# Two-layer block: sparse attention, gated recurrence, mixture of experts, adaptive gates

A Trainium2 kernel in Tile, and a series of changes to it. Each change is traced through the code, then its result is given.

The kernel runs 512 tokens of width 1024 through an attention mixer and a recurrent mixer, each followed by a 16-expert mixture, with modulation vectors and gates computed from a condition vector. `ada_parts` returns six pairs of a weight load and a product for each layer and step; `in_turn` issues the loads ahead of the products and interleaves them with other work. In `attend`, generators for scores and values are advanced against each other: TensorE forms scores, VectorE and ScalarE do the softmax, and TensorE transposes the probabilities and multiplies them by the values. Many of the weights pass through a two-slot `ring`, matrix products through PSUM tags `mm`, `tp` and `acc`, and each phase opens its own SBUF pool. Dependencies tracked on every tile's reads and writes order the engines and the DMAs, and a slot is reused only after all accesses to its earlier tile.

## The inputs

The reference program's inputs, by name, type and shape:

~~~text
x: float32 [1, 512, 1024]
c: float32 [1, 1024]
ada_w: float32 [2, 2, 1024, 3072]
ada_b: float32 [2, 2, 3072]
norm_g: float32 [2, 2, 1024]
rel_bias: float32 [32, 16]
nsa_w_in: float32 [1, 1024, 2608]
nsa_q_gain: float32 [1, 64]
nsa_k_gain: float32 [1, 3, 64]
nsa_cmp_pe: float32 [1, 2, 32, 64]
nsa_cmp_w1: float32 [1, 2, 2048, 64]
nsa_cmp_w2: float32 [1, 2, 64, 64]
nsa_w_out: float32 [1, 1024, 1024]
hgrn_w_in: float32 [1, 1024, 4096]
hgrn_lower_bounds: float32 [2, 1024]
hgrn_out_gain: float32 [1, 128]
hgrn_w_out: float32 [1, 1024, 1024]
moe_router_group: float32 [2, 1024, 4]
moe_router_expert: float32 [2, 1024, 16]
moe_w1: float32 [2, 16, 1024, 512]
moe_w3: float32 [2, 16, 1024, 512]
moe_w2: float32 [2, 16, 512, 1024]
~~~

## The kernel

This version passes the check below. Parts that the changes do not touch are left out, as marked.

~~~python
import math
from contextlib import ExitStack
import concourse.bass as bass
import concourse.tile as tile
from concourse import mybir
from concourse.masks import make_identity
from concourse._compat import with_exitstack
F32 = mybir.dt.float32
F32R = mybir.dt.float32r
BF16 = mybir.dt.bfloat16
I32 = mybir.dt.int32
AF = mybir.ActivationFunctionType
ALU = mybir.AluOpType
AX = mybir.AxisListType
T = 512
D = 1024
NT = T // 128
NK = D // 128
HEADS = 16
GROUPS = 4
DH = 64
NSA_IN = 2608
EPS = 1e-6
NEG = -1.0e30
TBW = 912
TBL = 1040
RING = 2
RINGB = 4
PINNED = 2
CAPS = [128] * 3 + [96] * 7 + [64] * 6
OFFS = [sum(CAPS[:i]) for i in range(16)]
SLOTS = sum(CAPS)
SPILL = 1536
HG_RATIO = 1.3
PBUFS = 6
AHEAD = 2
BLOCKS = {128: [(0, 64), (64, 64)], 96: [(0, 64), (64, 32)], 64: [(0, 64)]}
@with_exitstack
def kernel_body(ctx: ExitStack, tc: tile.TileContext, I, out, dbg=None, upto="all"):
    nc = tc.nc
    dbg = dbg or {}
    const = ctx.enter_context(tc.tile_pool(name="const", bufs=1))
    ring = ctx.enter_context(tc.tile_pool(name="ring", bufs=RING))
    small = ctx.enter_context(tc.tile_pool(name="small", bufs=4))
    dram = ctx.enter_context(tc.tile_pool(name="dram", bufs=1, space=bass.MemoryType.DRAM))
    psum = ctx.enter_context(tc.tile_pool(name="psum", bufs=1, space=bass.MemoryType.PSUM))
    def sb(name, side="left", bufs=1):
        return tc.tile_pool(name=name, bufs=bufs, side=side, reuse_waits="tile")
    def mm_ps(name):
        return psum.tile([128, 512], F32, tag="mm", bufs=3, name=name)
    def tp_ps(name):
        return psum.tile([128, 512], F32, tag="tp", bufs=3, name=name)
    def acc_ps(name):
        return psum.tile([128, 512], F32, tag="acc", bufs=2, name=name)
    def dump(name, ap, rows=slice(None)):
        if name in dbg:
            nc.sync.dma_start(out=dbg[name][rows], in_=ap)
    def load_w(src, pool=ring):
        w = pool.tile([128, 8, 512], F32, tag="w", name="w")
        nc.sync.dma_start(out=w, in_=src)
        return w
    x_in = I["x"].rearrange("o t d -> (o t) d")
    x2d = dram.tile([T, D], F32, name="x2d")
    yd = dram.tile([SLOTS + SPILL, D], F32, name="yd")
    xnd = dram.tile([T, D], F32, name="xnd")
    ident = const.tile([128, 128], F32, name="ident")
    make_identity(nc, ident)
    mhalf = const.tile([128, 1], F32, name="mhalf")
    nc.gpsimd.memset(mhalf, -0.5)
    last = CST["tri"][0]
    cst = const.tile([128, last], F32, name="cst")
    nc.scalar.dma_start(out=cst, in_=I["shape_consts"][:, 0:last])
    def cs(name):
        a, n = CST[name]
        return cst[:, a:a + n]
    tri = const.tile([128, 128], BF16, name="tri")
    ones = const.tile([128, 128], BF16, name="ones")
    nc.gpsimd.memset(ones, 1.0)
    def sigmoid_exp(dst, src):
        nc.scalar.activation(dst, src, AF.Exp, scale=-1.0)
        nc.vector.tensor_scalar(dst, dst, 1.0, None, op0=ALU.add)
        nc.vector.reciprocal(dst, dst)
    with sb("init") as init:
        trif = init.tile([128, 128], F32, name="trif")
        nc.scalar.dma_start(out=trif, in_=I["shape_consts"][:, last:last + 128])
        nc.vector.tensor_copy(tri, trif)
        vecs = init.tile([128, 128], F32, name="vecs")
        nc.scalar.dma_start(out=vecs[0:96], in_=I["ada_b"].rearrange("l s (k p) -> (l s k) p", p=128))
        nc.scalar.dma_start(out=vecs[96:128], in_=I["norm_g"].rearrange("l s (k p) -> (l s k) p", p=128))
        c8 = init.tile([8, 128], F32, name="c8")
        nc.scalar.dma_start(out=c8, in_=I["c"].rearrange("o (k p) -> (o k) p", p=128))
        gbias = const.tile([128, 4, 2, 128], F32, name="gbias")
        nc.gpsimd.memset(gbias, 0.0)
        for g in range(4):
            nc.scalar.dma_start(
                out=gbias[32 * g:32 * g + 1],
                in_=bass.AP(tensor=I["ada_b"].tensor, offset=I["ada_b"].offset + 2 * D + 128 * g,
                            ap=[[1, 1], [3 * D, 4], [512, 2], [1, 128]]))
        cols_ps = tp_ps("cols_ps")
        nc.tensor.transpose(cols_ps[:, 0:128], vecs, ident)
        cols = const.tile([128, 128], F32, name="cols")
        nc.vector.tensor_copy(cols, cols_ps[:, 0:128])
        c8s = init.tile([8, 128], F32, name="c8s")
        sigmoid_exp(c8s, c8)
        nc.vector.tensor_mul(c8s, c8s, c8)
        cond_ps = tp_ps("cond_ps")
        nc.tensor.transpose(cond_ps[:, 0:8], c8s, ident[0:8, 0:8])
        cond = const.tile([128, 8], F32, name="cond")
        nc.vector.tensor_copy(cond, cond_ps[:, 0:8])
    mods = {}
    gates = {}
    def ada_parts(l, s):
        aw = I["ada_w"][l, s]
        mod = const.tile([128, 16], F32, name=f"mod{l}{s}")
        gg = const.tile([128, 2, 128], F32, name=f"gg{l}{s}")
        mods[l, s] = mod
        gates[l, s] = gg
        def load(t, wpool):
            return load_w(aw[:, 512 * t:512 * t + 512].rearrange("(k p) n -> p k n", p=128), wpool)
        def part(t, w):
            ps = mm_ps("ada_ps")
            for k in range(NK):
                for g in range(4):
                    nc.tensor.matmul(ps[32 * g:32 * g + 32, 0:128], cond[:, k:k + 1].to_broadcast([128, 32]),
                                     w[:, k, 128 * g:128 * g + 128], start=(k == 0), stop=(k == NK - 1))
            if t >= 4:
                nc.vector.tensor_add(gg[:, t - 4], ps[:, 0:128], gbias[:, 2 * l + s, t - 4])
                return
            row = small.tile([128, 128], F32, tag="adarow", bufs=2, name="adarow")
            nc.vector.tensor_copy(row, ps[:, 0:128])
            tp = tp_ps("ada_tp")
            nc.tensor.transpose(tp[:, 0:128], row, ident)
            b0 = (2 * l + s) * 24 + 4 * t
            m4 = mod[:, 4 * t:4 * t + 4]
            nc.vector.tensor_add(m4, tp[:, 0:128:32], cols[:, b0:b0 + 4])
            if t >= 2:
                g0 = 96 + (2 * l + s) * 8 + 4 * (t - 2)
                nc.vector.scalar_tensor_tensor(m4, m4, 1.0, cols[:, g0:g0 + 4], op0=ALU.add, op1=ALU.mult)
        return [(lambda wpool=ring, t=t: load(t, wpool), lambda w, t=t: part(t, w)) for t in range(6)]
    def in_turn(parts, ahead, wpool=ring):
        q = []
        for load, part in parts:
            q.append((part, load(wpool)))
            if len(q) > ahead:
                part, w = q.pop(0)
                part(w)
            yield
# ... lines 148 to 150 left out
    def gate_tokens(pool, gg):
        gb = pool.tile([128, D], F32, tag="gateb", bufs=1, name="gateb")
        for t in range(2):
            ps = tp_ps("gate_ps")
            for g in range(4):
                nc.tensor.matmul(ps[:, 128 * g:128 * g + 128],
                                 ident[:, 32 * g:32 * g + 1].to_broadcast([128, 128]),
                                 gg[:, t, :], start=True, stop=True)
            nc.vector.tensor_copy(gb[:, 512 * t:512 * t + 512], ps)
        return gb
    def rms_rows(dst, src, n):
        ss = small.tile([128, 1], F32, tag="ss", name="ss")
        nc.scalar.activation(dst, src, AF.Square, accum_out=ss)
        nc.vector.tensor_scalar(ss, ss, 1.0 / n, EPS, op0=ALU.mult, op1=ALU.add)
        rs = small.tile([128, 1], F32, tag="rs", name="rs")
        nc.gpsimd.tensor_tensor(rs, ss, mhalf, op=ALU.pow)
        nc.vector.tensor_scalar(dst, src, rs, None, op0=ALU.mult)
        return rs
    def norm_T(pool, work, mod, load, before=None):
        hi = pool.tile([128, NK, T], F32R, name="hThi")
        lo = pool.tile([128, NK, T], F32R, name="hTlo")
        xn = work.tile([128, NT, D], F32, name="xn")
# ... lines 173 to 177 left out
        for i, (half, k) in enumerate(blocks):
# ... lines 179 to 186 left out
            hf = work.tile([128, 2, 256], F32, tag="hf", bufs=3, name="hf")
# ... lines 188 to 194 left out
    def run(g):
        for _ in g:
            pass
    def chain(*gens):
        for g in gens:
            yield from g
    def merge(main, other, ratio):
        due = 0.0
        for _ in main:
            due += ratio
            while due >= 1:
                due -= 1
                next(other, None)
            yield
    def split_k(pool, w, k, scale=None, bufs=9):
        a = pool.tile([128, 512], F32R, tag="whi", bufs=bufs, name="whi")
        b = pool.tile([128, 512], F32R, tag="wlo", bufs=bufs, name="wlo")
        if scale is None:
            nc.scalar.activation(a, w[:, k], AF.Copy)
            nc.vector.tensor_sub(b, w[:, k], a.bitcast(F32))
        else:
            nc.scalar.activation(a, w[:, k], AF.Copy, scale=scale)
            nc.vector.scalar_tensor_tensor(b, w[:, k], scale, a.bitcast(F32), op0=ALU.mult, op1=ALU.subtract)
        return a, b
# ... lines 219 to 255 left out
    def out_proj(pool, ot, wts, gate_b, src, xs, consume, scale=None):
        hl, late = [], None
        ws = [split_k(pool, wts[0], k, scale) for k in range(NK)]
        for nh in range(2):
            nxt = []
            cs = slice(512 * nh, 512 * nh + 512)
            for t in range(NT):
                ts = slice(128 * t, 128 * t + 128)
                if nh == 0:
                    nc.scalar.dma_start(out=xs[t], in_=src[ts])
                    a = pool.tile([128, NK, 128], F32R, tag="ohi", bufs=4, name="ohi")
                    b = pool.tile([128, NK, 128], F32R, tag="olo", bufs=4, name="olo")
# ... lines 268 to 282 left out
                y = pool.tile([128, 512], F32, tag="yres", bufs=2, name="yres")
# ... lines 284 to 289 left out
    def nsa(l, load, src, m, ada0, fill):
        win = I["nsa_w_in"][0]
        with ExitStack() as st:
            with ExitStack() as s2:
                ot, wts = nsa_heads(l, load, win, st, s2, ada0, fill)
            dump("ot", ot)
            mix_out(l, m, ot, wts, src)
    def nsa_heads(l, load, win, outer, st, ada0, fill):
        pool = st.enter_context(sb("nsa"))
        G = pool.tile([128, NT, 48], F32, name="G")
        kcT = pool.tile([128, 2, 128], F32R, name="kcT")
        vcp = pool.tile([128, HEADS, DH], F32, name="vcp")
        gkq = pool.tile([128, 3, DH], F32, name="gkq")
        tabd = dram.tile([HEADS, TBL], F32, name="tabd")
        def load_cols(c0, step, n):
            w = ring.tile([128, 8, 512], F32, tag="w", name="w")
            for j in range(512 // n):
                c = c0 + step * j
                nc.sync.dma_start(out=w[:, :, n * j:n * j + n],
                                  in_=win[:, c:c + n].rearrange("(k p) n -> p k n", p=128))
            return w
        split = ExitStack()
        wsp = split.enter_context(sb("wsplit", side="right"))
        with sb("first") as wk, sb("adaw", bufs=2) as aw:
# ... lines 314 to 317 left out
            def before(q):
                if q == 0:
                    wkvc.append(load_cols(1024, 512, 512))
                for i in (2 * q, 2 * q + 1):
                    ada0[i][1](early[i])
# ... lines 323 to 325 left out
            oh = wk.tile([33, TBL], F32, name="oh")
            nc.scalar.dma_start(out=oh, in_=I["bias_onehot"])
            rb = wk.tile([33, HEADS], F32, name="rb")
            nc.gpsimd.memset(rb, NEG)
            nc.scalar.dma_start(out=rb[0:32], in_=I["rel_bias"])
            qg = wk.tile([128, DH], F32, name="qg")
# ... lines 332 to 337 left out
            tabs = wk.tile([HEADS, TBL], F32, name="tabs")
# ... lines 339 to 345 left out
        def rms_heads(wk, ps, nb, nh):
            m = nb * nh
            sq = wk.tile([128, 512], F32, tag="sq", bufs=1, name="sq")
            nc.scalar.activation(sq[:, :m * DH].rearrange("p (b c) -> p b c", b=nb), ps, AF.Square)
            ss = small.tile([128, 8], F32, tag="ss8", name="ss8")
# ... lines 351 to 353 left out
            rs = small.tile([128, 8], F32, tag="rs8", name="rs8")
            nc.gpsimd.tensor_tensor(rs[:, :m], ss[:, :m], mhalf.to_broadcast([128, m]), op=ALU.pow)
            n = wk.tile([128, 8, DH], F32, tag="qn", bufs=2, name="qn")
# ... lines 357 to 361 left out
        def khl_of(wk, n, nh, gain):
# ... lines 363 to 366 left out
            khl = wk.tile([128, nh * 3 * DH], F32R, tag=f"khl{nh}", bufs=1, name="khl")
# ... lines 368 to 372 left out
        def half_tiles(half, qkv, wk):
# ... lines 374 to 378 left out
                def late():
                    for v in range(2):
                        tp = tp_ps("k_tp")
                        for j in range(4):
                            nc.tensor.transpose(tp[:, 128 * j:128 * j + 128], khl[:, j, DH * v:DH * v + 128], ident)
                        o, a = kT[:, v, :, :, 128 * t:128 * t + 128], tp.rearrange("p (b g q) -> p b g q", b=2, g=2)
                        if v:
                            nc.vector.tensor_copy(o, a)
                        else:
                            nc.scalar.activation(o, a, AF.Copy)
                return late
            def q_done(t, ps):
                n = rms_heads(wk, ps[:, None, :], 1, 8)
                qhl = wk.tile([128, 8, 2 * DH], F32R, tag="hl", bufs=1, name="qhl")
# ... lines 393 to 411 left out
        def compress(cp, wk, kv, x2, w1, w2):
# ... lines 413 to 433 left out
            hpe = cp.tile([128, 1], F32, name="hpe")
            nc.vector.tensor_copy(hpe, hp[:, 128:129])
            hid = cp.tile([128, 128], F32, name="hid")
            sg = wk.tile([128, 512], F32, tag="sq", bufs=1, name="sg")[:, 0:128]
# ... lines 438 to 459 left out
        def branch_gates(cp, wk, wg):
            hi, lo = h
            ga = cp.tile([128, 8, 48], F32R, name="wghi")
            gb = cp.tile([128, 8, 48], F32R, name="wglo")
# ... lines 464 to 472 left out
            g0 = wk.tile([128, 512], F32, tag="sq", bufs=1, name="g0")[0:48]
# ... lines 474 to 483 left out
        def qkv_tiles(qp):
            return (qp.tile([128, 2, 2, 2, T], F32R, name="kT"), qp.tile([128, NT, 2, 2, DH], F32, name="V"),
                    qp.tile([128, 8, T], F32R, name="qT"))
        ot = wts = None
        for half in range(2):
            with sb("qkv") as qp:
# ... lines 490 to 492 left out
                with sb("proj") as wk:
                    if half == 0:
                        with sb("cmp") as cp:
                            kv = cp.tile([128, NT, 512], F32, name="kv")
# ... lines 497 to 499 left out
                            w1 = cp.tile([128, 2, 16, DH], F32, name="cw1")
# ... lines 501 to 503 left out
                            w2 = cp.tile([128, 128], F32, name="cw2")
# ... lines 505 to 508 left out
                            pe = wk.tile([128, 512], F32, tag="sq", bufs=1, name="cpe")[0:32, 0:128]
                            nc.scalar.dma_start(out=pe,
                                                in_=I["nsa_cmp_pe"][0].rearrange("j (c r) d -> (j c) (r d)", r=2))
                            wg = cp.tile([128, 8, 48], F32, name="wg")
                            nc.scalar.dma_start(out=wg, in_=win[:, 2560:2608].rearrange("(k p) n -> p k n", p=128))
                            x2 = cp.tile([128, 2, 5, 264], F32, name="x2")
# ... lines 515 to 519 left out
                            pep = tp_ps("pe_ps")
                            nc.tensor.transpose(pep[:, 0:32], pe, ident[0:32, 0:32])
                            nc.vector.tensor_copy(x2[:, :, 4, 0:16], pep[:, 0:32].rearrange("p (j c) -> p j c", j=2))
                            run(merge(chain(branch_gates(cp, wk, wg), compress(cp, wk, kv, x2, w1, w2)), s, 1.2))
                            run(s)
                    else:
                        zero = wk.tile([128, D], F32, name="zero")
                        nc.gpsimd.memset(zero, 0.0)
                        for r in range(SLOTS, SLOTS + SPILL, 128):
                            nc.gpsimd.dma_start(out=yd[r:r + 128], in_=zero)
                        run(proj_stream(wsp, h, half_tiles(1, qkv, wk)))
                split.close()
                if half == 0:
                    ot = outer.enter_context(sb("ot", side="right")).tile([128, 8, T], F32, name="ot")
                with sb("attn") as at:
                    n = (len(fill) + 1) // 2 if half == 0 else len(fill)
                    part = [fill.pop(0) for _ in range(n)]
                    attend(at, half, qkv, kcT, vcp, G, tabd, ot, in_turn(part, 1), n)
                    if half == 1:
                        wts = out_weights(I["nsa_w_out"][0])
        return ot, wts
    def attend(at, half, qkv, kcT, vcp, G, tabd, ot, other, todo):
        kT, V, qT = qkv
        offs = [0, 128, 384, 768]
        tbs, pcts, ready, ops = {}, {}, {}, {}
        def load_tb(hd):
            tb = at.tile([128, TBW], F32, tag="tb", bufs=5, name="tb")
            nc.scalar.dma_start(out=tb, in_=bass.AP(tensor=tabd.tensor, offset=tabd.offset + hd * TBL,
                                                    ap=[[1, 128], [1, TBW]]))
            tbs[hd] = tb
        def compressed(g):
            sp = mm_ps("sc_ps")
            for hh in range(4):
                hl = 4 * (g % 2) + hh
                for t in range(NT):
                    o = sp[:, 128 * hh + 32 * t:128 * hh + 32 * t + 32]
                    for v in range(2):
                        nc.tensor.matmul(o, qT[:, hl, 128 * t:128 * t + 128], kcT[:, v, 32 * g:32 * g + 32],
                                         start=(v == 0), stop=(v == 1))
            yield
            sc = at.tile([128, 4, NT, 32], F32, tag="sc", bufs=1, name="sc")
            for hh in range(4):
                tb = tbs[4 * g + hh]
                nc.vector.tensor_add(sc[:, hh], sp[:, 128 * hh:128 * hh + 128].rearrange("p (t n) -> p t n", t=4),
                                     bass.AP(tensor=tb.tensor, offset=tb.offset + 415,
                                             ap=[tb.ap[0], [-128, 4], [16, 32]]))
            s16 = sc.rearrange("p h t n -> p (h t) n")
            mx = small.tile([128, 16], F32, tag="cmx", bufs=2, name="cmx")
            nc.vector.tensor_reduce(out=mx, in_=s16, op=ALU.max, axis=AX.X)
            nc.vector.tensor_scalar(mx, mx, 0.1 * NEG, None, op0=ALU.max)
            yield
            nc.vector.tensor_sub(s16, s16, mx[:, :, None].to_broadcast([128, 16, 32]))
            nc.scalar.activation(s16, s16, AF.Exp)
            yield
            z = small.tile([128, 16], F32, tag="cz", bufs=2, name="cz")
            nc.vector.tensor_reduce(out=z, in_=s16, op=ALU.add, axis=AX.X)
            nc.vector.tensor_scalar(z, z, 1e-30, None, op0=ALU.max)
            nc.vector.reciprocal(z, z)
            z4 = z.rearrange("p (h t) -> p h t", h=4)
            nc.vector.tensor_mul(z4, z4, G[:, :, 12 * g:12 * g + 12:3].rearrange("p t h -> p h t"))
            pc = at.tile([128, NT, 4, 32], F32, tag="pc", bufs=1, name="pc")
            for hh in range(4):
                nc.vector.tensor_mul(pc[:, :, hh, :], sc[:, hh],
                                     z[:, 4 * hh:4 * hh + 4, None].to_broadcast([128, 4, 32]))
# ... lines 584 to 586 left out
            for t in range(NT):
                nc.tensor.transpose(tp[:, 128 * t:128 * t + 128], pc[:, t].rearrange("p h n -> p (h n)"), ident)
            pct = at.tile([128, T], F32, tag="pct", bufs=2, name="pct")
# ... lines 590 to 592 left out
        def scores(pair, br):
            hd = 2 * pair
            gl = (hd // 4) % 2
            Ps = [at.tile([128, 1280], F32, tag="P", bufs=PBUFS, name="P") for _ in range(2)]
            nm = small.tile([128, 8], F32, tag="nm", bufs=4, name="nm")
            z = small.tile([128, 8], F32, tag="z", bufs=4, name="z")
            for t in (3, 2, 1, 0):
                n = 128 * (t + 1)
                for j in range(2):
                    sp = mm_ps("s_ps")
                    for v in range(2):
                        nc.tensor.matmul(sp[:, :n], qT[:, (hd + j) % 8, 128 * t:128 * t + 128], kT[:, v, br, gl, :n],
                                         start=(v == 0), stop=(v == 1))
                    ps = Ps[j][:, offs[t]:offs[t] + n]
                    i = 4 * j + t
                    nc.vector.tensor_tensor_reduce(ps, sp[:, :n], tbs[hd + j][:, 384 - 128 * t:512], scale=-1.0,
                                                   scalar=3.0e38, op0=ALU.add, op1=ALU.min, accum_out=nm[:, i:i + 1])
                    nc.scalar.activation(ps, ps, AF.Exp, bias=nm[:, i:i + 1], scale=-1.0, accum_out=z[:, i:i + 1])
                    yield
            nc.vector.reciprocal(z, z)
            z2 = z.rearrange("p (j t) -> p j t", j=2)
            c = 3 * hd + 1 + br
            nc.vector.tensor_mul(z2, z2, G[:, :, c:c + 4:3].rearrange("p t j -> p j t"))
            for j in range(2):
                for t in range(NT):
                    ps = Ps[j][:, offs[t]:offs[t] + 128 * (t + 1)]
                    i = 4 * j + t
                    nc.vector.tensor_scalar(ps, ps, z[:, i:i + 1], None, op0=ALU.mult)
            ready[pair, br] = Ps
            yield
        def values(pair, br):
            gl = (pair // 2) % 2
            Ps = ready.pop((pair, br))
            if br == 0:
                ops[pair] = acc_ps("o_ps")
            op = ops[pair]
            waiting = None
            def product(kc, pts):
                for j in range(2):
                    nc.tensor.matmul(op[64 * j:64 * j + 64, 128 * kc:512], V[:, kc, br, gl],
                                     pts[j][:, :128 * (NT - kc)], start=(br == 0 and kc == 0), stop=False)
            for kc in range(NT):
                n = 128 * (NT - kc)
                pts = []
                for j in range(2):
                    tp = tp_ps("p_tp")
                    for t in range(kc, NT):
                        nc.tensor.transpose(tp[:, 128 * (t - kc):128 * (t - kc) + 128],
                                            Ps[j][:, offs[t] + 128 * kc:offs[t] + 128 * kc + 128], ident)
                    pt = at.tile([128, 512], F32, tag="pt", bufs=4, name="pt")
                    if j and kc < 2:
                        nc.vector.tensor_copy(pt[:, :n], tp[:, :n])
                    else:
                        nc.scalar.activation(pt[:, :n], tp[:, :n], AF.Copy)
                    pts.append(pt)
                    if waiting:
                        product(*waiting)
                        waiting = None
                    yield
                waiting = (kc, pts)
            product(*waiting)
            if br == 1:
                for j in range(2):
                    nc.tensor.matmul(op[64 * j:64 * j + 64, :], vcp[:, 2 * pair + j, :], pcts[pair // 2],
                                     start=False, stop=True)
                nc.vector.tensor_copy(ot[:, pair].rearrange("p (t q) -> p t q", t=NT)[:, :, ::-1],
                                      op.rearrange("p (t q) -> p t q", t=NT))
        def begin(g):
            for hh in range(4):
                load_tb(4 * g + hh)
            yield from compressed(g)
        units = [(4 * half + u // 2, u % 2) for u in range(8)]
        fronts = [scores(*u) for u in units]
        steps = [9] * 8
        for u in (0, 4):
# ... lines 668 to 670 left out
        def advance(n):
            for _ in range(n):
                next(front, None)
        advance(sum(steps[:AHEAD]))
        for i, u in enumerate(units):
            n = steps[i + AHEAD] if i + AHEAD < 8 else 0
            done = 0
            for k, _ in enumerate(values(*u)):
                advance(n * (k + 1) // 8 - done)
# ... lines 680 to 682 left out
    def hgrn(l, m0, st0, fill):
        win = I["hgrn_w_in"][0]
        with ExitStack() as st:
# ... lines 686 to 699 left out
            with sb("hot", side="right") as otp:
                ot = otp.tile([128, 8, T], F32, name="ot")
                gain = otp.tile([128, 1], F32, name="gain")
# ... lines 703 to 709 left out
    def hgrn_load(win, c0, c1):
        w = ring.tile([128, 8, 512], F32, tag="w", name="w")
        for i, c in enumerate((c0, c1)):
            nc.sync.dma_start(out=w[:, :, 256 * i:256 * i + 256],
                              in_=win[:, c:c + 256].rearrange("(k p) n -> p k n", p=128))
        return w
    def bounds(pool, wk):
        lbc = pool.tile([128, 2, 8], F32, name="lbc")
        lb16 = wk.tile([16, 128], F32, name="lb16")
# ... lines 719 to 721 left out
        e = wk.tile([128, 2, 8], F32, name="lbe")
        nc.vector.tensor_copy(e, tp[:, 0:16].rearrange("p (l k) -> p l k", l=2))
        m = wk.tile([128, 8], F32, name="lbm")
# ... lines 725 to 734 left out
    def hgrn_heads(h, win, ot, wk, wsp, ws0, lbc, fill):
        parts = [{} for _ in range(4)]
        def f_done(s, j, ps):
            hd = 2 * s + j
            K = wk.tile([128, T], F32, tag="K", bufs=3, name="K")
            F = wk.tile([128, T], F32, tag="F", bufs=3, name="F")
            nc.scalar.activation(K, ps, AF.Sigmoid, scale=-1.0)
            nc.scalar.activation(F, ps, AF.Sigmoid)
            nc.vector.tensor_scalar(K, K, lbc[:, 1, hd:hd + 1], None, op0=ALU.mult)
            nc.vector.tensor_scalar(F, F, lbc[:, 1, hd:hd + 1], lbc[:, 0, hd:hd + 1], op0=ALU.mult, op1=ALU.add)
            parts[s]["K", j], parts[s]["F", j] = K, F
        def q_done(s, j, ps):
            q = wk.tile([128, T], F32, tag="q", bufs=3, name="q")
            nc.scalar.activation(q, ps, AF.Sigmoid)
            nc.vector.tensor_mul(q, q, ps)
            parts[s]["q", j] = q
        def vg_done(s, t, ps):
            if t == 0:
                for n in "vg":
                    parts[s][n] = wk.tile([128, NT, 256], F32, tag=n + "S", bufs=2, name=n + "S")
            v, g = parts[s]["v"], parts[s]["g"]
            nc.scalar.activation(v[:, t], ps[:, 0:256], AF.Copy)
            nc.scalar.activation(g[:, t], ps[:, 256:512], AF.Sigmoid)
            nc.vector.tensor_mul(g[:, t], g[:, t], ps[:, 256:512])
# ... lines 759 to 787 left out
    def hgrn_levels(wk, q, K, F, box):
        Tc = wk.tile([128, 512], F32, tag="Tc", bufs=2, name="Tc")
        Q = wk.tile([128, T], F32, tag="Q", bufs=2, name="Q")
# ... lines 791 to 793 left out
        def small_blocks(dst, off, qq):
            for i in range(4):
                for c in range(4):
                    r = slice(128 * i + 32 * c, 128 * i + 32 * c + 32)
                    nc.tensor.matmul(dst[32 * c:32 * c + 32, off + 32 * i:off + 32 * i + 32], K[:, r], qq[:, r],
                                     start=True, stop=True)
# ... lines 800 to 842 left out
    def hgrn_rest(wk, box, d, j, hd, ot):
        vS, gS = d["v"], d["g"]
        psA, psB, psC, psD = box["ps"]
        AD = wk.tile([128, NT, 128], F32, tag="AD", bufs=2, name="AD")
        AO = wk.tile([128, 6, 128], F32, tag="AO", bufs=1, name="AO")
        mk = wk.tile([128, 6, 128], F32, tag="mk", bufs=1, name="mk")
# ... lines 849 to 856 left out
        rd = wk.tile([128, 128], F32, tag="rd", bufs=1, name="rd")
# ... lines 858 to 877 left out
        on = wk.tile([128, NT, 128], F32, tag="on", bufs=1, name="on")
        po4 = po.rearrange("p (t d) -> p t d", t=NT)
        nc.scalar.activation(on, po4, AF.Square)
        ss = small.tile([128, 8], F32, tag="ss8", name="ss8")
        nc.vector.tensor_reduce(out=ss[:, 0:NT], in_=on, op=ALU.add, axis=AX.X)
        nc.vector.tensor_scalar(ss[:, 0:NT], ss[:, 0:NT], 1.0 / 128, EPS, op0=ALU.mult, op1=ALU.add)
        rs = small.tile([128, 8], F32, tag="rs8", name="rs8")
# ... lines 885 to 895 left out
    class Moe:
        def __init__(self, l, pool):
# ... lines 898 to 901 left out
            self.wr = pool.tile([128, NK, 20], F32, name="wr")
# ... lines 903 to 906 left out
            self.L = pool.tile([128, NT, 20], F32, name="logits")
            self.loaded = []
            self.loads = [(name, e) for e in range(16) for name in ("moe_w1", "moe_w3", "moe_w2")]
        def prepare(self):
            self.wra = self.pool.tile([128, NK, 20], F32, name="wra")
            nc.vector.tensor_mul(self.wra, self.wr, self.mod[:, 8:16, None].to_broadcast([128, NK, 20]))
            ps = tp_ps("br_ps")
            for k in range(NK):
                nc.tensor.matmul(ps[:, 0:20], self.mod[:, k:k + 1].to_broadcast([128, 128]), self.wr[:, k],
                                 start=(k == 0), stop=(k == NK - 1))
            self.brow = self.pool.tile([128, 20], F32, name="brow")
            nc.vector.tensor_copy(self.brow, ps[:, 0:20])
        def load(self, n, pool, eng=nc.sync):
            for _ in range(n):
                if not self.loads:
                    return
                name, p = self.loads.pop(0)
                w = pool.tile([128, 8, 512], F32, tag="w", name="w")
                dst = w if name != "moe_w2" else w.rearrange("p k n -> p (k n)").rearrange("p (f n) -> p f n", f=4)
                if p < PINNED:
                    eng.dma_start(out=dst, in_=I[name][self.l, p].rearrange("(k p) n -> p k n", p=128))
                else:
                    if name == "moe_w1":
                        self.eid = nc.values_load(self.ids[0:1, p:p + 1], engines=[mybir.EngineType.SP],
                                                  min_val=0, max_val=15)
                    nc.sync.dma_start(out=dst, in_=I[name][self.l, bass.ds(self.eid, 1)]
                                      .rearrange("o (k p) n -> p (o k) n", p=128))
                self.loaded.append(w)
        def tokens(self, t, xs):
            l = self.l
            r = slice(128 * t, 128 * t + 128)
            xn = self.work.tile([128, D], F32, tag="rows", bufs=2, name="xn")
            rs = rms_rows(xn, xs, D)
            nc.scalar.dma_start(out=xnd[r], in_=xn)
            def late():
                xt = self.work.tile([128, NK, 128], F32, tag="rowsT", bufs=2, name="xt")
# ... lines 943 to 957 left out
        def first_max(self, src, tag):
            pool = self.rp
            b = [128, NT, 4]
            m = pool.tile([128, NT], F32, name="m_" + tag)
            nc.vector.tensor_reduce(out=m, in_=src, op=ALU.max, axis=AX.X)
            oh = pool.tile(b, F32, name="oh_" + tag)
            nc.vector.tensor_tensor(oh, src, m[:, :, None].to_broadcast(b), op=ALU.is_equal)
            nc.vector.tensor_mul(oh, oh, cs("desc")[:, None, :].to_broadcast(b))
            s = pool.tile([128, NT], F32, name="s_" + tag)
# ... lines 967 to 969 left out
        def route(self):
            L = self.L
            self.count = self.pool.tile([128, 16], F32, name="count")
            self.gidx = [self.pool.tile([128, 16], I32, name="gidx" + n) for n in "ep"]
            self.ids = self.pool.tile([128, 16], I32, name="ids")
            self.eoff = self.pool.tile([128, 2, 16], F32, name="eoff")
            self.rank = [self.pool.tile([128, NT], F32, name=f"rank{k}") for k in range(2)]
            self.VL = [self.pool.tile([128, NT, 2, 16], BF16, name=f"VL{k}") for k in range(2)]
            with sb("route", side="right") as rp:
                self.route_in(rp, L)
        def route_in(self, pool, L):
# ... lines 981 to 983 left out
            pr = pool.tile([128, NT, 4, 4], F32, name="pr")
            nc.vector.tensor_mul(pr, L[:, :, 4:20].rearrange("p t (g j) -> p t j g", g=4),
                                 ohg[:, :, None, :].to_broadcast([128, NT, 4, 4]))
            le = pool.tile([128, NT, 4], F32, name="le")
# ... lines 988 to 990 left out
            l2 = pool.tile([128, NT, 4], F32, name="l2")
            nc.vector.scalar_tensor_tensor(l2, oh1, NEG, le, op0=ALU.mult, op1=ALU.add)
            oh2, m2 = self.first_max(l2, "2")
            E = []
            for k, oh in enumerate((oh1, oh2)):
                e = pool.tile([128, NT, 16], F32, name=f"E{k}")
# ... lines 997 to 1000 left out
            et = pool.tile([128, NT, 16], BF16, name="et")
# ... lines 1002 to 1011 left out
            R = []
            for k in range(2):
                tmp = pool.tile([128, NT, 16], F32, tag="rtmp", bufs=2, name="rtmp")
# ... lines 1015 to 1017 left out
                rh = pool.tile([128, NT, 128], BF16, name=f"R{k}")
# ... lines 1019 to 1025 left out
            eg = pool.tile([128, NT, 4], F32, name="eg")
            nc.vector.tensor_sub(eg, lg, mg[:, :, None].to_broadcast([128, NT, 4]))
            nc.scalar.activation(eg, eg, AF.Exp)
            pw = pool.tile([128, NT], F32, name="pw")
            nc.vector.tensor_reduce(out=pw, in_=eg, op=ALU.add, axis=AX.X)
            v2 = pool.tile([128, NT], F32, name="v2")
            nc.vector.tensor_sub(v2, m2, m1)
            nc.scalar.activation(v2, v2, AF.Exp)
            den = pool.tile([128, NT], F32, name="den")
# ... lines 1035 to 1040 left out
            for k in range(2):
                def of(src, tag):
                    tmp = pool.tile([128, NT, 16], F32, tag="rtmp", bufs=2, name="rtmp")
                    nc.vector.tensor_mul(tmp, E[k], src[:, None, :].to_broadcast([128, NT, 16]))
                    v = pool.tile([128, NT], F32, tag=tag, bufs=2, name=tag)
                    nc.vector.tensor_reduce(out=v, in_=tmp, op=ALU.add, axis=AX.X)
                    return v
                rk, over = self.rank[k], pool.tile([128, NT], F32, tag="over", bufs=2, name="over")
# ... lines 1049 to 1055 left out
        def order(self, pool, tok):
            key = pool.tile([128, 16], F32, name="key")
            nc.vector.scalar_tensor_tensor(key, self.count, 16.0, cs("pin"), op0=ALU.mult, op1=ALU.add)
            b = [128, 16, 16]
            pm = pool.tile(b, F32, name="pm")
            nc.vector.tensor_tensor(pm, key[:, None, :].to_broadcast(b), key[:, :, None].to_broadcast(b), op=ALU.is_gt)
            pos = pool.tile([128, 16], F32, name="pos")
# ... lines 1063 to 1065 left out
            def moved(dst, src, by):
                tmp = pool.tile(b, F32, tag="pmtmp", bufs=2, name="pmtmp")
                nc.vector.tensor_mul(tmp, pm if by == "expert" else pm.rearrange("p e q -> p q e"),
                                     src[:, None, :].to_broadcast(b))
                nc.vector.tensor_reduce(out=dst, in_=tmp, op=ALU.add, axis=AX.X)
            v = pool.tile([128, 2, 16], F32, name="pmv")
# ... lines 1072 to 1078 left out
        def slots(self, R, gidx):
# ... lines 1080 to 1084 left out
            part = small.tile([128, 16], F32, tag="tgp", bufs=2, name="tgp")
# ... lines 1086 to 1089 left out
        def gate(self):
            gg = gates[self.l, 1]
            self.gate_of = {}
            for m in (64, 32):
# ... lines 1094 to 1101 left out
                g = self.pool.tile([128, w], F32, name=f"gate{m}")
                nc.vector.tensor_copy(g, ps[:, :w])
                self.gate_of[m] = g
        def gather(self, gidx, rows):
            hg = self.work.tile([128, D], F32, tag="rows", bufs=3, name="hg")
            nc.gpsimd.indirect_dma_start(out=hg[0:rows], out_offset=None, in_=xnd[:, :],
                                         in_offset=bass.IndirectOffsetOnAxis(ap=gidx[0:rows], axis=0))
            return hg
        def transposed(self, hg, rows):
            hgt = self.work.tile([128, NK, 128], F32, tag="rowsT", bufs=2, name="hgt")
# ... lines 1112 to 1126 left out
        def hidden(self, hgt, ws, blocks):
            pool = self.work
            gt = pool.tile([128, 512], F32, tag="g", bufs=2, name="g")
            for r, m in blocks:
# ... lines 1131 to 1137 left out
                sl = pool.tile([64, 512], F32, tag="sl", bufs=2, name="sl")
# ... lines 1139 to 1143 left out
        def hidden_T(self, gt, rows):
            tp = tp_ps("g_tp")
            for f in range(4):
                nc.tensor.transpose(tp[:, rows * f:rows * f + rows], gt[0:rows, 128 * f:128 * f + 128],
                                    ident[0:rows, 0:rows])
            gT = self.work.tile([128, 4, 128], F32, tag="gT", bufs=2, name="gT")
            nc.scalar.activation(gT[:, :, 0:rows], tp[:, 0:4 * rows].rearrange("p (f q) -> p f q", f=4), AF.Copy)
            return gT
        def store(self, gT, w2, dst, blocks):
            w2v = w2.rearrange("p k n -> p (k n)").rearrange("p (f n) -> p f n", f=4)
            for r, m in blocks:
# ... lines 1155 to 1160 left out
                y = self.work.tile([128, w], F32, tag=f"y{m}", bufs=4, name="y")
# ... lines 1162 to 1164 left out
        def weights(self, e):
            i = len(self.loaded)
            while i < 3 * e + 3:
                self.load(1, self.pools[i % len(self.pools)], nc.gpsimd if i < len(self.pools) else nc.sync)
                i += 1
            return self.loaded[3 * e:3 * e + 3]
        def experts(self):
            S = {}
            def step(name, p, f):
                if 0 <= p < 16:
                    S[name, p] = f(p)
            for i in range(-4, 16):
# ... lines 1177 to 1182 left out
                step("g", i + 1, lambda p: self.hidden(S.pop(("hgt", p)), S["w", p], BLOCKS[CAPS[p]]))
        def rest(self, gidx, row, ws):
            gT = self.hidden_T(self.hidden(self.transposed(self.gather(gidx, 128), 128), ws, BLOCKS[128]), 128)
            self.store(gT, ws[2], yd[bass.ds(row, 128)], BLOCKS[128])
        def rest_weights(self, pool, e):
            ws = [pool.tile([128, 8, 512], F32, name="o" + n) for n in ("moe_w1", "moe_w3", "moe_w2")]
# ... lines 1189 to 1199 left out
        def rest_table(self, pool, p):
            R = []
            for k in range(2):
                rh = pool.tile([128, NT, 128], BF16, tag="oR", bufs=2, name="oR")
                for t in range(NT):
                    nc.vector.tensor_scalar(rh[:, t], cs("iota"), 128.0 * p, self.rank[k][:, t:t + 1],
                                            op0=ALU.add, op1=ALU.is_equal)
                R.append(rh)
            self.slots(R, self.tab[:, p])
        def overfull(self, pool):
            fl = pool.tile([128, 6, 16], F32, name="ovfl")
            eq = pool.tile([128, 16, 16], F32, name="oveq")
            info = pool.tile([128, 50], F32, name="ovinfo")
            self.ovi = self.pool.tile([128, 50], I32, name="ovi")
            full, over, a, b, val, base = (fl[:, i] for i in range(6))
            row = cs("iota")[:, 0:16]
            nc.vector.tensor_sub(over, self.count, self.eoff[:, 0])
            nc.vector.tensor_scalar(over, over, 0.0, None, op0=ALU.max)
# ... lines 1218 to 1220 left out
            def before(src):
                x, y = a, b
                nc.vector.tensor_copy(x, src)
                for s in (1, 2, 4, 8):
                    nc.vector.tensor_copy(y[:, 0:s], x[:, 0:s])
                    nc.vector.tensor_add(y[:, s:16], x[:, s:16], x[:, 0:16 - s])
                    x, y = y, x
                nc.vector.tensor_sub(x, x, src)
                return x
            nc.vector.tensor_scalar(base, before(over), float(SLOTS), None, op0=ALU.add)
            nc.vector.tensor_tensor(eq, before(full)[:, None, :].to_broadcast([128, 16, 16]),
                                    row[:, :, None].to_broadcast([128, 16, 16]), op=ALU.is_equal)
            for i, src in enumerate((row, over, base)):
                nc.vector.tensor_mul(val, full, src)
                tmp = pool.tile([128, 16, 16], F32, tag="ovtmp", bufs=2, name="ovtmp")
                nc.vector.tensor_mul(tmp, eq, val[:, None, :].to_broadcast([128, 16, 16]))
                nc.vector.tensor_reduce(out=info[:, 16 * i:16 * i + 16], in_=tmp, op=ALU.add, axis=AX.X)
            nc.vector.tensor_copy(self.ovi, info)
            return base
        def overflow(self):
            l, ovi = self.l, self.ovi
            n = nc.values_load(ovi[0:1, 48:49], min_val=0, max_val=15)
            with tc.If(n > 0):
                self.tab = self.pool.tile([128, 4, 16], I32, name="tab")
                with sb("ovt") as pool:
                    self.rest_table(pool, 0)
                    with tc.If(nc.values_load(ovi[0:1, 49:50], min_val=0, max_val=T) > 128):
                        for p in range(1, 4):
                            self.rest_table(pool, p)
                with sb("ovw") as wp:
                    with tc.For_i(0, n, 1) as i:
                        e = nc.values_load(ovi[0:1, bass.ds(i, 1)], min_val=0, max_val=15)
                        c = nc.values_load(ovi[0:1, bass.ds(i + 16, 1)], min_val=0, max_val=T)
                        r = nc.values_load(ovi[0:1, bass.ds(i + 32, 1)], min_val=SLOTS, max_val=SLOTS + 2 * T)
                        ws = self.rest_weights(wp, e)
                        def block(p):
                            gi = wp.tile([128, 1], I32, tag="ogi", bufs=2, name="ogi")
                            nc.vector.tensor_copy(gi, self.tab[:, p, bass.ds(e, 1)])
                            self.rest(gi, r + 128 * p, ws)
                        block(0)
                        with tc.If(c > 128):
                            for p in range(1, 4):
                                block(p)
# ... lines 1264 to 1274 left out
    def out_weights(w):
        return [load_w(w[:, 512 * nh:512 * nh + 512].rearrange("(k p) n -> p k n", p=128)) for nh in range(2)]
    def mix_out(l, m, ot, wts, src, scale=None):
        xp = m.under.enter_context(sb("mx"))
        m.x = [xp.tile([128, D], F32, name=f"x{t}") for t in range(NT)]
# ... lines 1280 to 1288 left out
    def moe_out(pool, m, t):
        for k in range(2):
            w, row = combine[m.l, k]
            y = pool.tile([128, D], F32, tag="yk", bufs=4, name="yk")
            nc.gpsimd.indirect_dma_start(out=y, out_offset=None, in_=yd[:, :],
                                         in_offset=bass.IndirectOffsetOnAxis(ap=row[:, t:t + 1], axis=0))
            nc.vector.scalar_tensor_tensor(m.x[t], y, w[:, t:t + 1], m.x[t], op0=ALU.mult, op1=ALU.add)
        return m.x[t]
# ... lines 1297 to 1299 left out
    combine = {(l, k): (const.tile([128, NT], F32, name=f"cw{l}{k}"), const.tile([128, NT], I32, name=f"cr{l}{k}"))
               for l in range(2) for k in range(2)}
    def load_x(work, t):
        xs = work.tile([128, D], F32, tag="xs", bufs=4, name="xs")
        nc.scalar.dma_start(out=xs, in_=x_in[128 * t:128 * t + 128])
        return xs
# ... lines 1306 to 1316 left out
CST = {}
CST_N = 0
# ... lines 1319 to 1326 left out
    def put(name, v):
        a, n = CST[name]
        c[:, a:a + n] = v
# ... lines 1330 to 1342 left out
def _bias_onehot():
    import numpy as np
    starts = [0, 1, 2, 3, 4, 5, 6, 7, 8, 9, 10, 11, 12, 13, 14, 15, 16, 21, 27, 35, 46, 59, 77, 99, 128, 166, 216,
              280, 363, 470]
    oh = np.zeros((33, TBL), np.float32)
    for i in range(TBL):
        d = 511 - i
        oh[sum(s <= d for s in starts) - 1 if d >= 0 else 32, i] = 1.0
    return oh
_INS = ['x', 'c', 'ada_w', 'ada_b', 'norm_g', 'rel_bias', 'nsa_w_in', 'nsa_q_gain', 'nsa_k_gain', 'nsa_cmp_pe',
        'nsa_cmp_w1', 'nsa_cmp_w2', 'nsa_w_out', 'hgrn_w_in', 'hgrn_lower_bounds', 'hgrn_out_gain', 'hgrn_w_out',
        'moe_router_group', 'moe_router_expert', 'moe_w1', 'moe_w3', 'moe_w2']
def kernel(**inputs):
# ... lines 1356 to 1364 left out
    for name, a in given.items():
        arrays[f"in_{name}_dram"] = a
        aps[name] = nc.dram_tensor(f"in_{name}_dram", a.shape, mybir.dt.from_np(a.dtype), kind="ExternalInput").ap()
    out = nc.dram_tensor("out_0_dram", (1, T, D), F32, kind="ExternalOutput").ap()
# ... lines 1369 to 1373 left out
~~~

## The check

Each version is built for the chip and then run in the instruction-level simulator with its race detector on. The run must end, and the outputs must be finite and agree with the reference within bounds. A version can fail by a data race (a PSUM bank conflict among them), a semaphore race, a deadlock, NaN or inf, wrong values, a read of memory that it has not written, or a refusal by the build. The simulator fills memory that was never written with NaN and refuses most reads of bytes that still belong to an earlier tile. Tile gives a tile its slot at its first write; tiles of one tag take their slots in the order in which the code first writes them, while other ready work may be reordered; a deadlock over slots is found when the kernel is built.

## Change 1, to the kernel above

~~~diff
--- before.py
+++ after.py
@@ -557,13 +557,13 @@
                         nc.tensor.matmul(o, qT[:, hl, 128 * t:128 * t + 128], kcT[:, v, 32 * g:32 * g + 32],
                                          start=(v == 0), stop=(v == 1))
             yield
-            sc = at.tile([128, 4, NT, 32], F32, tag="sc", bufs=1, name="sc")
+            sc = at.tile([128, NT, 4, 32], F32, tag="sc", bufs=1, name="sc")
             for hh in range(4):
                 tb = tbs[4 * g + hh]
-                nc.vector.tensor_add(sc[:, hh], sp[:, 128 * hh:128 * hh + 128].rearrange("p (t n) -> p t n", t=4),
+                nc.vector.tensor_add(sc[:, :, hh], sp[:, 128 * hh:128 * hh + 128].rearrange("p (t n) -> p t n", t=4),
                                      bass.AP(tensor=tb.tensor, offset=tb.offset + 415,
                                              ap=[tb.ap[0], [-128, 4], [16, 32]]))
-            s16 = sc.rearrange("p h t n -> p (h t) n")
+            s16 = sc.rearrange("p t h n -> p (t h) n")
             mx = small.tile([128, 16], F32, tag="cmx", bufs=2, name="cmx")
             nc.vector.tensor_reduce(out=mx, in_=s16, op=ALU.max, axis=AX.X)
             nc.vector.tensor_scalar(mx, mx, 0.1 * NEG, None, op0=ALU.max)
~~~

The change stores `sc` in token-block-then-head order and makes the score add and the `s16` view follow it, leaving the code from `z4` on as it was. Two things are to be checked: whether `z4` pairs each entry of `z` with the gate in `G` of the same head and block, and whether `sc[:, hh]` in the `pc` loop selects the scores of head `hh`.

The add now writes `sc[:, :, hh]`, so `sc` runs by block t and then head h, and `s16` row 4t+h is head h of block t. `z` is reduced from `s16`, so its entry 4t+h belongs to that same pair. The line `z4 = z.rearrange("p (h t) -> p h t", h=4)` reads entry 4a+b as head a, block b, and `G` is turned to that order too. Entry 1, which is head 1 of block 0, is multiplied by the gate of head 0 in block 1. Only the four entries with h equal to t meet their own gate.

In the `pc` loop, `sc[:, hh]` indexes the axis that is now the block, and returns the four heads of block `hh`. The destination `pc[:, :, hh, :]` takes them as the four blocks of head `hh`. So `pc` at block 1, head 0 holds the scores of block 0, head 1. Every shape is still [128, 4, 32], so nothing is refused, and `pct` carries twelve of sixteen slices in the wrong place to the product with `vcp`. The attention output is wrong.

Verdict: it gives wrong values.

Result: the version gave wrong values.

~~~text
output 0 (1, 512, 1024): relative error 1.076e+00 (under 2e-2 is asked for); farthest at (0, 269, 453): -108.31151580810547 for 40.299903869628906
~~~

## Change 2, to the kernel above

~~~diff
--- before.py
+++ after.py
@@ -89,13 +89,6 @@
         nc.scalar.dma_start(out=vecs[96:128], in_=I["norm_g"].rearrange("l s (k p) -> (l s k) p", p=128))
         c8 = init.tile([8, 128], F32, name="c8")
         nc.scalar.dma_start(out=c8, in_=I["c"].rearrange("o (k p) -> (o k) p", p=128))
-        gbias = const.tile([128, 4, 2, 128], F32, name="gbias")
-        nc.gpsimd.memset(gbias, 0.0)
-        for g in range(4):
-            nc.scalar.dma_start(
-                out=gbias[32 * g:32 * g + 1],
-                in_=bass.AP(tensor=I["ada_b"].tensor, offset=I["ada_b"].offset + 2 * D + 128 * g,
-                            ap=[[1, 1], [3 * D, 4], [512, 2], [1, 128]]))
         cols_ps = tp_ps("cols_ps")
         nc.tensor.transpose(cols_ps[:, 0:128], vecs, ident)
         cols = const.tile([128, 128], F32, name="cols")
@@ -116,6 +109,13 @@
         mods[l, s] = mod
         gates[l, s] = gg
         def load(t, wpool):
+            if t == 4:
+                nc.gpsimd.memset(gg, 0.0)
+                for g in range(4):
+                    nc.scalar.dma_start(out=gg[32 * g:32 * g + 1],
+                                        in_=bass.AP(tensor=I["ada_b"].tensor,
+                                                    offset=I["ada_b"].offset + 3 * D * (2 * l + s) + 2 * D + 128 * g,
+                                                    ap=[[1, 1], [512, 2], [1, 128]]))
             return load_w(aw[:, 512 * t:512 * t + 512].rearrange("(k p) n -> p k n", p=128), wpool)
         def part(t, w):
             ps = mm_ps("ada_ps")
@@ -124,7 +124,7 @@
                     nc.tensor.matmul(ps[32 * g:32 * g + 32, 0:128], cond[:, k:k + 1].to_broadcast([128, 32]),
                                      w[:, k, 128 * g:128 * g + 128], start=(k == 0), stop=(k == NK - 1))
             if t >= 4:
-                nc.vector.tensor_add(gg[:, t - 4], ps[:, 0:128], gbias[:, 2 * l + s, t - 4])
+                nc.vector.tensor_add(gg[:, t - 4], gg[:, t - 4], ps[:, 0:128])
                 return
             row = small.tile([128, 128], F32, tag="adarow", bufs=2, name="adarow")
             nc.vector.tensor_copy(row, ps[:, 0:128])
@@ -557,13 +557,13 @@
                         nc.tensor.matmul(o, qT[:, hl, 128 * t:128 * t + 128], kcT[:, v, 32 * g:32 * g + 32],
                                          start=(v == 0), stop=(v == 1))
             yield
-            sc = at.tile([128, 4, NT, 32], F32, tag="sc", bufs=1, name="sc")
+            sc = at.tile([128, NT, 4, 32], F32, tag="sc", bufs=1, name="sc")
             for hh in range(4):
                 tb = tbs[4 * g + hh]
-                nc.vector.tensor_add(sc[:, hh], sp[:, 128 * hh:128 * hh + 128].rearrange("p (t n) -> p t n", t=4),
+                nc.vector.tensor_add(sc[:, :, hh], sp[:, 128 * hh:128 * hh + 128].rearrange("p (t n) -> p t n", t=4),
                                      bass.AP(tensor=tb.tensor, offset=tb.offset + 415,
                                              ap=[tb.ap[0], [-128, 4], [16, 32]]))
-            s16 = sc.rearrange("p h t n -> p (h t) n")
+            s16 = sc.rearrange("p t h n -> p (t h) n")
             mx = small.tile([128, 16], F32, tag="cmx", bufs=2, name="cmx")
             nc.vector.tensor_reduce(out=mx, in_=s16, op=ALU.max, axis=AX.X)
             nc.vector.tensor_scalar(mx, mx, 0.1 * NEG, None, op0=ALU.max)
@@ -575,17 +575,14 @@
             nc.vector.tensor_reduce(out=z, in_=s16, op=ALU.add, axis=AX.X)
             nc.vector.tensor_scalar(z, z, 1e-30, None, op0=ALU.max)
             nc.vector.reciprocal(z, z)
-            z4 = z.rearrange("p (h t) -> p h t", h=4)
-            nc.vector.tensor_mul(z4, z4, G[:, :, 12 * g:12 * g + 12:3].rearrange("p t h -> p h t"))
-            pc = at.tile([128, NT, 4, 32], F32, tag="pc", bufs=1, name="pc")
-            for hh in range(4):
-                nc.vector.tensor_mul(pc[:, :, hh, :], sc[:, hh],
-                                     z[:, 4 * hh:4 * hh + 4, None].to_broadcast([128, 4, 32]))
+            z4 = z.rearrange("p (t h) -> p t h", h=4)
+            nc.vector.tensor_mul(z4, z4, G[:, :, 12 * g:12 * g + 12:3])
+            nc.vector.tensor_mul(s16, s16, z[:, :, None].to_broadcast([128, 16, 32]))
             yield
             yield
             tp = tp_ps("pc_tp")
             for t in range(NT):
-                nc.tensor.transpose(tp[:, 128 * t:128 * t + 128], pc[:, t].rearrange("p h n -> p (h n)"), ident)
+                nc.tensor.transpose(tp[:, 128 * t:128 * t + 128], sc[:, t].rearrange("p h n -> p (h n)"), ident)
             pct = at.tile([128, T], F32, tag="pct", bufs=2, name="pct")
             nc.scalar.activation(pct, tp, AF.Copy)
             pcts[g] = pct
~~~

The change drops `gbias`, seeds `gg` with the bias in `load` at `t == 4` for `part` to add to, and normalises `sc` in place of filling `pc`. Two things are to be checked: whether each `gg` is seeded before `part` first adds into it, and whether `z`, the slice of `G` and the transposed `sc` columns share one block-and-head order.

`load` at `t == 4` issues `nc.gpsimd.memset(gg, 0.0)` over both halves, then four DMAs that put the bias on rows 0, 32, 64 and 96. `part` takes as `w` the tile its `load` returns. `in_turn` calls the loads in list order, each before its own `part`, and takes 4 ahead of 5. The seed therefore stands in the code before the adds for 4 and 5, and the tracked accesses to `gg` order memset, DMAs and `tensor_add`. Each half is added to once, and only `ps` is an input from PSUM, within the limit of one tensor input that the Trainium skill's "PSUM — Partial Sum Buffer" sets for VectorE.

`s16` row 4t+h is block t, head h, and so is entry 4t+h of `z`. `z4` now splits as "p (t h) -> p t h", and `G[:, :, 12 * g:12 * g + 12:3]` has axes block, head. The multiply on `s16` scales each row by its own entry. `sc[:, t]` flattens to column 32h+n, the layout `pc[:, t]` had, so `pct` receives the same matrix.

Verdict: it passes the check.

Result: the version passed the check.

## Change 3, to the kernel above

~~~diff
--- before.py
+++ after.py
@@ -124,7 +124,7 @@
                     nc.tensor.matmul(ps[32 * g:32 * g + 32, 0:128], cond[:, k:k + 1].to_broadcast([128, 32]),
                                      w[:, k, 128 * g:128 * g + 128], start=(k == 0), stop=(k == NK - 1))
             if t >= 4:
-                nc.vector.tensor_add(gg[:, t - 4], ps[:, 0:128], gbias[:, 2 * l + s, t - 4])
+                nc.vector.tensor_add(gg[:, t - 4], gg[:, t - 4], ps[:, 0:128])
                 return
             row = small.tile([128, 128], F32, tag="adarow", bufs=2, name="adarow")
             nc.vector.tensor_copy(row, ps[:, 0:128])
~~~

The change makes `part` add the product in `ps` to the present contents of `gg`, in place of adding `gbias` to it. Two things are to be checked: whether `gg[:, t - 4]` has been written before `tensor_add` reads it, and whether the bias loaded into `gbias` still reaches the gates that `gate_tokens` reads.

`ada_parts`, printed whole, makes `gg` with `const.tile([128, 2, 128], F32, name=f"gg{l}{s}")`, which writes nothing, and stores it in `gates`. `load` fills a weight tile only. The one instruction in the function that writes `gg` is the `tensor_add` in `part`, for t = 4 into `gg[:, 0]` and for t = 5 into `gg[:, 1]`. With the diff that same instruction has `gg[:, t - 4]` as its first input.

When `part` first runs with t = 4, the eight rounds of matmuls have filled `ps`, and VectorE then reads 128 columns of `gg` on 128 partitions. These bytes have had no writer, and the instruction that would write them first is the one reading them. The simulator refuses this read of unwritten memory.

The second place fails too: `gbias` is still cleared and loaded by its four DMAs, but `part` no longer reads it, so the rows 32g that `gate_tokens` picks from `gg` carry no bias. That fault would show only when outputs are compared; the unwritten read stops the version first.

Verdict: it reads memory that it has not written, or goes out of bounds.

Result: the version read memory that it had not written, or went out of bounds.

~~~text
RuntimeError: Attempt to read data for sbuf tensor gg00_116 (id: 19) accessed memory that's uninitialized
~~~
